# A change to a kernel

A Trainium2 kernel in raw Bass. Each change is traced through the code before it is run; then its result is given, and at the end why.

## The inputs

From the reference program:

~~~python
D_MODEL = 1024
BATCH = 1
SEQ = 1024
DEPTH = 1
HEAD_DIM = 64
N_HEADS = 8
N_KV_HEADS = 2
GQA_GROUP = N_HEADS // N_KV_HEADS
WINDOW = 128
BLOCK = 128
ROT_DIM = HEAD_DIM // 4
ROPE_THETA = 500000.0
ATTN_WIDTH = N_HEADS * HEAD_DIM
KV_WIDTH = N_KV_HEADS * HEAD_DIM
CHUNK = 128
G_GROUPS = 8
G_GROUP_DIM = 64
G_WIDTH = G_GROUPS * G_GROUP_DIM
Q_END = ATTN_WIDTH
K_END = Q_END + KV_WIDTH
V_END = K_END + KV_WIDTH
Z_END = V_END + 2 * G_WIDTH
GA_END = Z_END + D_MODEL
IN_COLS = GA_END + D_MODEL
N_GROUPS = 4
EXPERTS_PER_GROUP = 8
N_EXPERTS = N_GROUPS * EXPERTS_PER_GROUP
TOP_K = 2
D_EXPERT = 512
EPS = 1e-5
NEG_INF = -1e30
kernel_name = "hybrid_swa_sink_chunked_gmlp_hier_moe"
_drawn_inputs = setup_inputs
def setup_inputs(seed: int = 0) -> dict:
    key = jax.random.key(seed)
    ks = jax.random.split(key, 24)
    n = lambda k, shape, scale: jax.random.normal(k, shape, jnp.float32) * scale
    return {
        "x": n(ks[0], (BATCH, SEQ, D_MODEL), 1.0),
        "norm1_g": 1.0 + n(ks[1], (DEPTH, D_MODEL), 0.05),
        "w_in": n(ks[2], (DEPTH, D_MODEL, IN_COLS), D_MODEL ** -0.5),
        "attn_sinks": n(ks[3], (DEPTH, N_HEADS), 1.0),
        "gmlp_ln_g": 1.0 + n(ks[4], (DEPTH, G_WIDTH), 0.05),
        "gmlp_ln_b": n(ks[5], (DEPTH, G_WIDTH), 0.05),
        "gmlp_ws": n(ks[6], (DEPTH, G_GROUPS, CHUNK, CHUNK), CHUNK ** -0.5),
        "gmlp_bs": 1.0 + n(ks[7], (DEPTH, G_GROUPS, CHUNK), 0.1),
        "w_attn_branch": n(ks[8], (DEPTH, ATTN_WIDTH, D_MODEL), ATTN_WIDTH ** -0.5),
        "w_gmlp_branch": n(ks[9], (DEPTH, G_WIDTH, D_MODEL), G_WIDTH ** -0.5),
        "w_out": n(ks[10], (DEPTH, D_MODEL, D_MODEL), D_MODEL ** -0.5),
        "norm2_g": 1.0 + n(ks[11], (DEPTH, D_MODEL), 0.05),
        "router_group_w": n(ks[12], (DEPTH, D_MODEL, N_GROUPS), D_MODEL ** -0.5),
        "router_group_b": n(ks[13], (DEPTH, N_GROUPS), 0.01),
        "router_expert_w": n(ks[14], (DEPTH, D_MODEL, N_EXPERTS), D_MODEL ** -0.5),
        "router_expert_b": n(ks[15], (DEPTH, N_EXPERTS), 0.01),
        "expert_w_gate": n(ks[16], (DEPTH, N_EXPERTS, D_MODEL, D_EXPERT), D_MODEL ** -0.5),
        "expert_w_up": n(ks[17], (DEPTH, N_EXPERTS, D_MODEL, D_EXPERT), D_MODEL ** -0.5),
        "expert_w_down": n(ks[18], (DEPTH, N_EXPERTS, D_EXPERT, D_MODEL), D_EXPERT ** -0.5),
        "final_norm_g": 1.0 + n(ks[19], (D_MODEL,), 0.05),
    }
def setup_inputs(seed=0):
    import zlib
    import numpy as np
    out = dict(_drawn_inputs(seed))
    spreads = {}
    factors = {'attn_sinks': 6.922, 'router_group_b': 5.232, 'router_expert_b': 4.779}
    for name, (base, spread) in spreads.items():
        noise = np.random.default_rng([zlib.crc32(name.encode()), seed]).standard_normal(out[name].shape)
        drawn = base * np.exp(spread * noise) if base else spread * noise
        out[name] = __import__('jax').numpy.asarray(drawn.astype(out[name].dtype))
    for name, factor in factors.items():
        out[name] = (out[name] * factor).astype(out[name].dtype)
    return out
~~~

## The kernel

This version passes the check below. Parts that the changes do not touch are left out, as marked.

~~~python
from contextlib import ExitStack
import numpy as np
import concourse.bass as bass
from concourse import mybir
F32 = mybir.dt.float32
F32R = mybir.dt.float32r
BF16 = mybir.dt.bfloat16
I32 = mybir.dt.int32
ACT = mybir.ActivationFunctionType
ALU = mybir.AluOpType
AX_X = mybir.AxisListType.X
P = 128
SEQ = 1024
D = 1024
KT = D // P
TILES = SEQ // P
HEADS, KV_HEADS, HD = 8, 2, 64
PAIRS = HEADS // KV_HEADS
ROT = HD // 4
QKV = HEADS * HD + 2 * KV_HEADS * HD
GW = 512
GROUPS = 8
Z_U0 = QKV
Z_V0 = Z_U0 + GW
GA0 = Z_V0 + GW
GG0 = GA0 + D
IN_COLS = GG0 + D
# ... lines 28 to 31 left out
NEG = -1e30
HALF = 512
# ... lines 34 to 40 stand in the diff
LOGITS = GPAD + NE
FAR = 4096
SLAB_A, SLAB_B, SLAB_C0, SLAB_C1, SLAB_E0, SLAB_E1, SLAB_O, SLAB_X = 0, 3, 7, 10, 13, 16, 19, 23
# ... lines 44 to 46 left out
C_ID, C_SLOT, C_TRI, C_COS, C_SIN = 0, 128, 256, 384, 512
C_GROUP, C_IOTA32, C_P, C_TILE, C_J = 640, 672, 704, 705, 713
C_END = C_J + MAX_OVER + 1
M_CAUSAL = 5 * 256
M_END = M_CAUSAL + 128
def constants():
    c = np.zeros((P, C_END), np.float32)
    p = np.arange(P)
    c[:, C_ID:C_ID + P] = np.eye(P)
    c[:, C_SLOT:C_SLOT + P] = p[None] + 1
    c[:, C_TRI:C_TRI + P] = p[:, None] < p[None]
# ... lines 58 to 69 left out
    before = np.where(p[:, None] < p[None], 0, NEG)
# ... lines 71 to 76 left out
def wait(eng, sem, count):
    if type(count) is int and count <= 0:
        return
    eng.wait_ge(sem, count)
def wait_apart(eng, sem, count, carrier, more=()):
    for s, c in [(sem, count), *more]:
        wait(eng, s, c)
    if type(count) is not int:
        carrier()
# ... lines 86 to 99 left out
def build(nc, x, norm1_g, w_in, attn_sinks, gmlp_ln_g, gmlp_ln_b, gmlp_ws, gmlp_bs, w_attn_branch,
          w_gmlp_branch, w_out, norm2_g, router_group_w, router_group_b, router_expert_w,
          router_expert_b, expert_w_gate, expert_w_up, expert_w_down, final_norm_g, consts, masks,
          out, debug):
    def scratch(name, cols):
        if name in debug:
            return debug[name]
        return nc.dram_tensor(name, (SEQ, cols), F32, kind="Internal").ap()
    qkv_d = scratch("qkv_d", QKV)
# ... lines 109 to 111 left out
    am_d = scratch("am_d", D)
    mixed_d = scratch("mixed_d", D)
    h2_d = scratch("h2_d", D)
    acc_d = scratch("acc_d", D)
    x_rows = x[0]
    out_rows = out[0]
    win = w_in[0].rearrange("(k p) n -> p k n", p=P)
# ... lines 119 to 125 stand in the diff
    for c0, branch in ((GA0, wab), (GG0, wgb)):
        for c in range(2):
            lo, hi = c * HALF, (c + 1) * HALF
            slabs += [win[:, 0:4, c0 + lo:c0 + hi], win[:, 4:8, c0 + lo:c0 + hi], branch[:, :, lo:hi]]
    for h in range(2):
        for c in range(2):
            slabs.append(wo[:, 4 * h:4 * h + 4, c * HALF:(c + 1) * HALF])
    assert len(slabs) == SLAB_X
    with ExitStack() as ctx:
# ... lines 135 to 138 left out
        def sem(name):
            return ctx.enter_context(nc.semaphore(name))
# ... lines 141 to 143 left out
        sth = sb("sth", [P, KT, P], F32R)
        stl = sb("stl", [P, KT, P], F32R)
# ... lines 146 to 149 left out
        con = sb("con", [P, C_END])
        maskb = sb("maskb", [P, 5, 256], BF16)
        identb = sb("identb", [P, P], BF16)
        trib = sb("trib", [P, P], BF16)
# ... lines 154 to 166 left out
        mhalf = sb("mhalf", [P, 1])
        epsc = sb("epsc", [P, 1])
# ... lines 169 to 171 left out
        rstd = sb("rstd", [P, TILES])
        hrstd = sb("hrstd", [P, TILES])
# ... lines 174 to 179 left out
        pA = [ps("pA0", [P, 2, HALF]), ps("pA1", [P, 2, HALF])]
# ... lines 181 to 216 left out
        gf = area(late, 3072, D)
        e_hot = area(late, 4096, 512).bitcast(BF16).rearrange("p (i s) -> p i s", i=TILES)
        route = area(late, 5792, ITEMS * TILES * 5 // 2).bitcast(BF16).rearrange("p (m i c) -> p m i c", m=ITEMS, i=TILES)
        pos = area(late, 4608, ITEMS, TILES)
        junk = area(late, 5280, 512).bitcast(BF16)
# ... lines 222 to 234 left out
        wts = area(late, 7344, 4)
        mone = area(late, 7348, 1)
# ... lines 237 to 243 stand in the diff
        e_grow = sb("e_grow", [P, 1], I32)
        e_srow = sb("e_srow", [P, 1], I32)
# ... lines 246 to 249 left out
        over_n = sb("over_n", [P, 1], I32)
        o_sel = area(late, 7552, NE)
# ... lines 252 to 259 stand in the diff
            "x_turned", "xgt_done", "sq_done", "eps_done", "rstd_done"))
        tile_done, act_evac, dve_evac, rope_done = (sem(n) for n in ("tile_done", "act_evac", "dve_evac", "rope_done"))
        qkv_out = [sem("qkv_out0"), sem("qkv_out1")]
        qkv_in = [sem("qkv_in0"), sem("qkv_in1")]
        qk_turned, qT_done, kT_done, s_done, nmax_done, exp_done, p_turned, pT_done, pv_done, o_done = (sem(n) for n in (
            "qk_turned", "qT_done", "kT_done", "s_done", "nmax_done", "exp_done", "p_turned", "pT_done", "pv_done", "o_done"))
        sink_arg, sink_exp, zv_done, zv_read, hrstd_done = (sem(n) for n in (
            "sink_arg", "sink_exp", "zv_done", "zv_read", "hrstd_done"))
        z_out = [sem("z_out0"), sem("z_out1")]
        ao_out = [sem("ao_out0"), sem("ao_out1")]
        src_in = [sem("src_in0"), sem("src_in1")]
        z_in = [sem("z_in0"), sem("z_in1")]
        am_in = [sem("am_in0"), sem("am_in1")]
        g_out = [sem("g_out0"), sem("g_out1")]
        gate_out = [sem("gate_out0"), sem("gate_out1")]
        src_turned, hi_src, lo_src = (sem(n) for n in ("src_turned", "hi_src", "lo_src"))
        gelu_done, ln_stat, ln_eps, ln_rstd, ln_done, mix_done, g_done = (sem(n) for n in (
            "gelu_done", "ln_stat", "ln_eps", "ln_rstd", "ln_done", "mix_done", "g_done"))
        mix_in = [sem("mix_in0"), sem("mix_in1")]
        ox_in = [sem("ox_in0"), sem("ox_in1")]
        mix_turned, x2_done, sq2_done, eps2_done, rstd2_done, h2_done, h2_turned, h2T_done, log_done, log_read = (sem(n) for n in (
            "mix_turned", "x2_done", "sq2_done", "eps2_done", "rstd2_done", "h2_done", "h2_turned", "h2T_done", "log_done", "log_read"))
        acc_out, h2_out = sem("acc_out"), sem("h2_out")
        route_set, top_done, exps_done, ranks_done, pos_done, w_step, w_done, over_listed = (sem(n) for n in (
            "route_set", "top_done", "exps_done", "ranks_done", "pos_done", "w_step", "w_done", "over_listed"))
        pos_copied, hot_done, tab_done, tab_read, row_copied, xs_in, xs_turned, hi_xs, lo_xs = (sem(n) for n in (
            "pos_copied", "hot_done", "tab_done", "tab_read", "row_copied", "xs_in", "xs_turned", "hi_xs", "lo_xs"))
# ... lines 287 to 293 stand in the diff
        def expert_slab(e, j):
            if type(e) is int and e == 0:
# ... lines 296 to 324 left out
        def split_hi(act, base, times=0):
            slot, uses, _ = raw_slot(base, times)
            wait(act, raw_in[slot], uses * 16)
            wait(act, slab_free, base + times * 6 - SPLIT_SLOTS + 1)
            nc.scalar.activation(whi[:, base % SPLIT_SLOTS, :], raw_slots[slot], ACT.Copy).then_inc(hi_conv, 1)
        def split_lo(dve, base, times=0):
            slot, uses, _ = raw_slot(base, times)
            wait(dve, raw_in[slot], uses * 16)
# ... lines 333 to 336 left out
        def slab_ready(pe, base, times=0):
            wait(pe, hi_conv, base + times * 6 + 1)
            wait(pe, lo_conv, base + times * 6 + 1)
        def product(out_ap, hi, lo, base, col, width, k, k_slab, first, last):
            s = base % SPLIT_SLOTS
            at = k_slab * width[0] + col
            wh, wl = whi[:, s, at:at + width[1]], wlo[:, s, at:at + width[1]]
            nc.tensor.matmul(out_ap, hi[:, k, :], wh, start=first, stop=False)
            nc.tensor.matmul(out_ap, hi[:, k, :], wl, start=False, stop=False)
            return nc.tensor.matmul(out_ap, lo[:, k, :], wh, start=False, stop=last)
        block = ctx.enter_context(nc.Block())
        @block.sync
        def _(sp):
            def load(src, base, times=0):
# ... lines 351 to 353 left out
                dst = raw_slots[slot].rearrange("p (k n) -> p k n", n=src.shape[-1])
                sp.dma_start(dst, src).then_inc(raw_in[slot], 16)
# ... lines 356 to 358 left out
            def load_slabs(*numbers):
                for n in numbers:
                    if n < SLAB_X:
                        load(slabs[n], n)
                    else:
                        e, j = (0, n - SLAB_X) if n < SLAB_X + 4 else (1, n - SLAB_X - 4)
                        load(expert((expert_w_gate, expert_w_up)[j // 2], e, j % 2), n)
# ... lines 366 to 373 stand in the diff
                sp.dma_start(b_qkv[:, u, :], qkv_d[rows(t), :]).then_inc(qkv_in[u], 16)
            def stage_a(pair, u, first, last):
# ... lines 376 to 382 left out
            def prepare_b():
                load_slabs(6, 7)
# ... lines 385 to 388 left out
            load_slabs(8)
# ... lines 390 to 398 left out
            def load_sum(c_stage, t, u, pair):
                wait(sp, gate_out[u], 64 * (c_stage - 2) + 16 * pair + 16)
                col = (c_stage - 2) * HALF
                sp.dma_start(c_z[u][:, 0:HALF], am_d[rows(t), col:col + HALF]).then_inc(am_in[u], 16)
# ... lines 403 to 423 left out
            for c_stage in range(4):
# ... lines 425 to 427 left out
                def stage_c(pair, u, first, last):
# ... lines 429 to 444 left out
                    sp.dma_start(dst_d[rows(t), col:col + HALF], c_out[:, u, :]).then_inc(gate_out[u], 16)
# ... lines 446 to 459 left out
            def stage_o(pair, u, first, last):
# ... lines 461 to 465 left out
                sp.dma_start(acc_d[rows(t), :], o_x2).then_inc(acc_out, 16)
# ... lines 467 to 470 left out
            over_tiles(sp, stage_o, before_last=lambda: load_slabs(25, 26))
            sp.wait_ge(acc_out, 16 * TILES)
            load_slabs(27)
# ... lines 474 to 484 left out
            with sp.Fori(0, MAX_OVER) as item:
                with sp.If(n_over > item):
                    e = sp.value_load(over_ei[0:1, bass.ds(item, 1)], min_val=0, max_val=NE - 1)
# ... lines 488 to 507 stand in the diff
            pool.dma_start(bs[:], gmlp_bs).then_inc(small_in, 16)
            pool.dma_start(sinks[:], attn_sinks.broadcast_to([P, HEADS])).then_inc(small_in, 16)
            pool.dma_start(router_w[:, :, 0:N_GRP], router_group_w[0].rearrange("(k p) n -> p k n", p=P)).then_inc(small_in, 16)
            pool.dma_start(router_w[:, :, GPAD:], router_expert_w[0].rearrange("(k p) n -> p k n", p=P)).then_inc(small_in, 16)
            pool.dma_start(router_b[:, 0:N_GRP], router_group_b.broadcast_to([P, N_GRP])).then_inc(small_in, 16)
            pool.dma_start(router_b[:, GPAD:], router_expert_b.broadcast_to([P, NE])).then_inc(small_in, 16)
            def inverse_root(src, eps_sem, eps_count, dst, done):
                nc.gpsimd.tensor_tensor(src, src, epsc[:], ALU.add).then_inc(eps_sem, 1)
                wait(pool, eps_sem, eps_count)
                nc.gpsimd.tensor_tensor(dst, src, mhalf[:], ALU.pow).then_inc(done, 1)
            def stage_a(pair, u, first, last):
                t = 2 * pair + u
                wait_apart(pool, sq_done, t + 1, carry(0))
# ... lines 521 to 526 stand in the diff
                causal = m_in[:, M_CAUSAL:M_END].unsqueeze(1).broadcast_to([P, GROUPS, P])
                nc.gpsimd.tensor_tensor(wsT[:], wsT[:], causal, ALU.mult).then_inc(setup_done, 1)
            over_tiles(pool, stage_a, before_last=set_up)
            pool.wait_ge(ws_turned, 1)
            for n, v in enumerate((gmlp_ln_g, gmlp_ln_b)):
                pool.dma_start(chan[:, n, :], v.broadcast_to([P, GW])).then_inc(chan_in, 16)
            def ln_root(pair, u, first, last):
                t = 2 * pair + u
                wait_apart(pool, ln_stat, t + 1, carry(0))
                inverse_root(lnmv[:, u, 1:2], ln_eps, t + 1, lnrs[:, u:u + 1], ln_rstd)
            over_tiles(pool, ln_root)
            pool.wait_ge(ln_done, TILES)
            pool.dma_start(chan[:].rearrange("p a n -> p (a n)"), norm2_g.broadcast_to([P, D])).then_inc(g2_in, 16)
            pool.wait_ge(dve_evac, 4 * TILES)
            nc.gpsimd.memset(mone, -1.0).then_inc(w_done, 2)
            nc.gpsimd.tensor_copy(route[:, 0:NE, :, 0], con[:, C_P:C_P + 1].unsqueeze(2).broadcast_to([P, NE, TILES]))
            nc.gpsimd.tensor_copy(route[:, 0:NE, :, 1], con[:, C_TILE:C_TILE + TILES].unsqueeze(1).broadcast_to([P, NE, TILES]))
            def weights(t, u):
                G = nc.gpsimd
                wait_apart(pool, exps_done, t + 1, carry(7))
# ... lines 547 to 558 left out
                G.tensor_tensor(wq[:, 2, :], wq[:, 0, :], wq[:, 1, :], ALU.add)
# ... lines 560 to 573 left out
            def norm2_root(pair, u, first, last):
                t = 2 * pair + u
                wait_apart(pool, sq2_done, t + 1, carry(0))
                inverse_root(meansq[:, u:u + 1], eps2_done, t + 1, rstd2[:, u:u + 1], rstd2_done)
                if not (type(t) is int and t < 2):
                    weights(t - 2, u)
# ... lines 580 to 595 stand in the diff
                    out=e_xs, out_offset=None, in_=h2_d,
                    in_offset=bass.IndirectOffsetOnAxis(ap=e_grow[:, 0:1], axis=0),
                    bounds_check=SEQ - 1, oob_is_err=False).then_inc(xs_in, 16)
            def scatter(m):
                wait_apart(pool, y_out, 16 * m, carry(5))
                nc.gpsimd.tensor_copy(e_srow[:], e_row[:, bass.ds(m, 1)]).then_inc(srow_copied, 1)
                wait_apart(pool, srow_copied, m + 1, carry(6), [(y_done, m + 1)])
                nc.gpsimd.indirect_dma_start(
                    out=acc_d, out_offset=bass.IndirectOffsetOnAxis(ap=e_srow[:, 0:1], axis=0),
                    in_=e_y, in_offset=None, bounds_check=SEQ - 1, oob_is_err=False,
                    compute_op=ALU.add).then_inc(y_out, 16)
            pool.wait_ge(pos_done, 1)
# ... lines 608 to 615 stand in the diff
                    one_hot(e + 2)
                if not fixed or 2 <= e <= NE + 1:
# ... lines 618 to 628 left out
            with pool.Fori(0, MAX_OVER) as item:
                with pool.If(n_over > item):
                    one_hot(item + NE, [(over_pos, item + 1)])
                    gather(item + NE)
                    scatter(item + NE)
                    pool.drain()
                    wait_apart(pool, y_out, (item + NE + 1) * 16, carry(0))
# ... lines 636 to 652 stand in the diff
                wait(act, half_free, n - 1)
                nc.scalar.activation(sth[:, 4 * h:4 * h + 4, :], xgt[:, 4 * h:4 * h + 4, rows(t_next)], ACT.Copy).then_inc(hi_half, 1)
            def square_a(t, u, pair):
# ... lines 656 to 658 left out
                nc.scalar.activation(a_junk, a_x[:, u, :], ACT.Square, scale=D ** -0.5,
                                     accum_out=meansq[:, u:u + 1]).then_inc(sq_done, 1)
# ... lines 661 to 667 left out
            def stage_a(pair, u, first, last):
# ... lines 669 to 677 left out
                scale = rstd[:, bass.ds(t, 1)]
                nc.scalar.activation(a_qkv[:, u, 0:512].rearrange("p (j m d) -> p m j d", m=2, d=HD),
                                     pA[u][:, 0, :].rearrange("p (m j d) -> p m j d", m=2, d=HD), ACT.Copy, scale=scale)
                nc.scalar.activation(a_qkv[:, u, 512:QKV], pA[u][:, 1, 0:256], ACT.Copy, scale=scale).then_inc(act_evac, 1)
# ... lines 682 to 687 left out
            def stage_b(pair, u, first, last):
# ... lines 689 to 715 left out
                scale = rstd[:, bass.ds(t, 1)]
                nc.scalar.activation(b_z[:, 1, :], pA[0][:, 0, :], ACT.Copy, scale=scale).then_inc(zv_read, 1)
                stage_half(1, t_next, half_no(1, t + 1, 1), 1)
                act.drain()
                wait_apart(act, half_free, half_no(1, t, 1) + 1, carry)
                nc.scalar.activation(b_z[:, 0, :], pA[0][:, 1, :], ACT.Copy, scale=scale).then_inc(act_evac, 1)
            over_tiles(act, stage_b, [lambda: split_hi(act, 7)], lambda: split_hi(act, 8))
            for c_stage in range(4):
# ... lines 724 to 731 left out
                def stage_c(pair, u, first, last):
# ... lines 733 to 746 left out
                    nc.scalar.activation(c_out[:, u, :], pA[u][:, 0, :], ACT.Tanh, scale=hrstd[:, bass.ds(t, 1)]).then_inc(act_evac, 1)
                n0 = (SLAB_C0, SLAB_C1, SLAB_E0, SLAB_E1)[c_stage] + 3
                over_tiles(act, stage_c, [lambda n=n: split_hi(act, n) for n in (n0, n0 + 1)], lambda: split_hi(act, n0 + 2))
            def stage_mix(t, h):
                wait(act, mix_turned, 2 * t + h + 1)
                wait(act, half_free, half_no(6, t, h) - 1)
                nc.scalar.activation(sth[:, 4 * h:4 * h + 4, :].rearrange("p k t -> p (k t)"), pX[:, h, :], ACT.Copy, scale=0.5).then_inc(hi_half, 1)
# ... lines 754 to 761 left out
            def router_exps(t, u):
                act.drain()
                wait(act, top_done, t + 1)
                wait(act, w_done, t + 1)
                nc.scalar.activation(gexp, lg[:, u, 0:N_GRP], ACT.Exp, bias=ntop[:, u, 0:1], accum_out=gsum[:, u])
                nc.scalar.activation(ex[:, u], e8[:, u, 1:2], ACT.Exp, bias=ntop[:, u, 1:2]).then_inc(exps_done, 1)
            def stage_o(pair, u, first, last):
# ... lines 769 to 771 left out
                if not first:
# ... lines 773 to 778 left out
                nc.scalar.activation(junk, o_x2, ACT.Square, scale=D ** -0.5, accum_out=meansq[:, u:u + 1]).then_inc(sq2_done, 1)
                if not (type(t) is int and t < 2):
# ... lines 781 to 788 stand in the diff
            def stage_xs(m, item=None):
                wait(act, xs_turned, m + 1)
                wait(act, slab_free, before(up_count, m, item))
                nc.scalar.copy(sth[:, 0:4, :].rearrange("p k t -> p (k t)"), pX[:, 0, :])
                nc.scalar.copy(sth[:, 4:8, :].rearrange("p k t -> p (k t)"), pX[:, 1, :]).then_inc(hi_xs, 1)
            def silu(m, item=None):
                wait(act, slab_free, gate_count(m, item))
                wait(act, hid_done, m)
                nc.scalar.activation(e_sil, pA[0][:, 0, :], ACT.Silu).then_inc(sil_done, 1)
# ... lines 798 to 801 left out
            def scaled_y(m, item=None):
                wait(act, slab_free, down_count(m, item))
                wait(act, y_out, 16 * m)
                nc.scalar.activation(e_y, pA[1][:, :, :].rearrange("p a n -> p (a n)"), ACT.Copy,
                                     scale=e_ws[:, bass.ds(m, 1)]).then_inc(y_done, 1)
# ... lines 807 to 835 left out
            with act.Fori(0, MAX_OVER) as item:
                with act.If(n_over > item):
                    stage_xs(item + NE, item)
                    for j in range(6):
                        split_hi(act, *over_slab(item, j))
                    silu(item + NE, item)
# ... lines 842 to 850 stand in the diff
            V.memset(epsc[:], EPS)
            V.memset(mhalf[:], -0.5).then_inc(mh_set, 1)
            V.memset(onesb[:], 1.0)
# ... lines 854 to 862 stand in the diff
                                g1[:].unsqueeze(2).broadcast_to([P, KT, P]), ALU.mult).then_inc(xgt_done, 1)
            def stage_half(t_next, n, h):
                wait(dve, hi_half, n + 1)
                wait(dve, half_free, n - 1)
                V.tensor_sub(stl[:, 4 * h:4 * h + 4, :], xgt[:, 4 * h:4 * h + 4, rows(t_next)],
                             sth[:, 4 * h:4 * h + 4, :].bitcast(F32)).then_inc(lo_half, 1)
            dve.wait_ge(g1_in, 16)
# ... lines 870 to 876 left out
            def stage_a(pair, u, first, last):
# ... lines 878 to 885 left out
                prod = a_rot[:, 0, :].rearrange("p (h d) -> p h d", d=ROT)
# ... lines 887 to 892 stand in the diff
                V.tensor_tensor(turn[:, :, 8:16], heads[:, :, 0:8], table(C_SIN, 8, 8), ALU.mult)
                dve.drain()
                V.tensor_tensor(heads[:, :, 0:ROT], prod, turn, ALU.add).then_inc(rope_done, 1)
            over_tiles(dve, stage_a, [lambda: split_lo(dve, 3), lambda: split_lo(dve, 4)], lambda: split_lo(dve, 5))
            dve.wait_ge(small_in, 16 * 6)
            V.tensor_scalar(nsinks[:], sinks[:], -1.0, None, ALU.mult)
            dve.wait_ge(rstd_done, TILES)
            V.tensor_scalar(hrstd[:], rstd[:], 0.5, None, ALU.mult).then_inc(hrstd_done, 1)
            V.memset(b_kT, 0.0)
            dve.drain()
            def stage_b(pair, u, first, last):
# ... lines 904 to 906 left out
                V.tensor_copy(b_v[:, u, :], b_qkv[:, u, 640:QKV])
# ... lines 908 to 910 left out
                V.tensor_copy(lnst[:, 0:1], mhalf[:]).then_inc(kT_done, 1)
# ... lines 912 to 935 left out
                V.tensor_tensor(sinke[:], sinks[:], nmax[:], ALU.add).then_inc(sink_arg, 1)
# ... lines 937 to 951 left out
            for c_stage in range(4):
# ... lines 953 to 960 left out
                def ln_apply(t, u):
# ... lines 962 to 967 left out
                    V.tensor_tensor(v, v, chan[:, 1, :], ALU.add).then_inc(ln_done, 1)
                if gmlp:
                    dve.wait_ge(chan_in, 32)
# ... lines 971 to 1017 left out
            dve.wait_ge(g2_in, 16)
# ... lines 1019 to 1022 left out
            def keep_logits(t, u):
                wait(dve, log_done, t + 1)
                wait(dve, w_done, t + 1)
                V.tensor_tensor(lg[:, u, :], p6[:, 0:LOGITS], router_b[:], ALU.add).then_inc(log_read, 1)
# ... lines 1027 to 1045 left out
            def stage_o(pair, u, first, last):
# ... lines 1047 to 1053 left out
                V.tensor_tensor(o_x2, pA[u][:, :, :].rearrange("p a n -> p (a n)"), o_x[:, u, :], ALU.add).then_inc(x2_done, 1)
                if not first:
# ... lines 1056 to 1063 left out
                if not first:
# ... lines 1065 to 1070 left out
            V.tensor_copy(e_tab[:], mhalf[:].broadcast_to([P, 5])).then_inc(route_set, 1)
            dve.wait_ge(ranks_done, 1)
            V.tensor_copy(count, p6[:, TILES * NE:(TILES + 1) * NE])
# ... lines 1074 to 1082 stand in the diff
                for n in range(1, TILES):
                    then(V.scalar_tensor_tensor(out=over, in0=count, scalar=n * P + 0.5, in1=over, op0=ALU.is_gt, op1=ALU.add))
                then(V.tensor_copy(ends, over))
                for n in (1, 2, 4, 8, 16):
                    then(V.tensor_copy(other, ends))
                    then(V.tensor_tensor(ends[:, n:NE], other[:, n:NE], other[:, 0:NE - n], ALU.add))
                then(V.tensor_copy(over_n[:], ends[:, NE - 1:NE]))
                ends_bc = ends.unsqueeze(1).broadcast_to([P, MAX_OVER + 1, NE])
                numbers = con[:, C_J:C_J + MAX_OVER + 1]
                then(V.tensor_tensor(passed, ends_bc, numbers.unsqueeze(2).broadcast_to([P, MAX_OVER + 1, NE]), ALU.is_le))
                then(V.tensor_reduce(over_e[:], passed, AX_X, ALU.add))
# ... lines 1094 to 1097 left out
                V.tensor_scalar(over_shift[:], over_shift[:], 1.0, float(P), ALU.add, ALU.mult).then_inc(over_listed, 1)
            def tables(m):
                wait(dve, tab_done, m + 1)
                V.tensor_copy(e_tab[:], p7[:, 0:5])
                dve.drain()
                V.scalar_tensor_tensor(out=e_row[:, bass.ds(m, 1)], in0=e_tab[:, 0:1], scalar=float(FAR), in1=e_tab[:, 1:2],
                                       op0=ALU.add, op1=ALU.add)
                V.tensor_reduce(e_ws[:, bass.ds(m, 1)], e_tab[:, 2:5], AX_X, ALU.add)
                dve.drain()
                V.tensor_copy(e_tab[:, 0:1], mhalf[:]).then_inc(tab_read, 1)
            def stage_xs(m, item=None):
                wait(dve, hi_xs, m + 1)
                V.tensor_sub(stl[:, :, :].rearrange("p k t -> p (k t)"), pX[:, :, :].rearrange("p a n -> p (a n)"),
                             sth[:, :, :].rearrange("p k t -> p (k t)").bitcast(F32)).then_inc(lo_xs, 1)
            def hidden(m, item=None):
# ... lines 1113 to 1115 left out
                V.tensor_tensor(e_hid, e_sil, pA[0][:, 1, :], ALU.mult).then_inc(hid_done, 1)
            def stage_hid(m, item=None):
                wait(dve, hi_hid, m + 1)
# ... lines 1119 to 1129 stand in the diff
                if not fixed or 1 <= e < NE - 1:
                    split_lo(dve, *expert_slab(e + 1, 0))
# ... lines 1132 to 1144 left out
                if not fixed or e + 2 < NE:
                    tables(e + 2)
# ... lines 1147 to 1159 left out
            with dve.Fori(0, MAX_OVER) as item:
                with dve.If(n_over > item):
                    then(V.tensor_scalar(o_sel[:], con[:, C_IOTA32:C_IOTA32 + NE], over_e[:, bass.ds(item, 1)], None, ALU.is_equal))
                    V.tensor_tensor(picked, route[:, 0:NE, :, :].rearrange("p e i c -> p (i c) e"),
                                    o_sel[:].unsqueeze(1).broadcast_to([P, TILES * 5, NE]), ALU.mult)
                    then(V.tensor_tensor(ppicked, pos[:, 0:NE, :].rearrange("p e i -> p i e"),
                                         o_sel[:].unsqueeze(1).broadcast_to([P, TILES, NE]), ALU.mult))
                    V.tensor_reduce(small[:, 0:TILES * 5], picked, AX_X, ALU.add)
                    then(V.tensor_reduce(small[:, TILES * 5:TILES * 6], ppicked, AX_X, ALU.add))
                    V.tensor_copy(route[:, bass.ds(item + NE, 1), :, :].rearrange("p a i c -> p (a i c)"),
                                  small[:, 0:TILES * 5])
                    then(V.tensor_scalar(pos[:, bass.ds(item + NE, 1), :].rearrange("p a i -> p (a i)"),
                                         small[:, TILES * 5:TILES * 6],
                                         over_shift[:, bass.ds(item, 1)], None, ALU.subtract))
                    V.tensor_copy(e_tab[:, 0:1], mhalf[:]).then_inc(over_pos, 1)
                    tables(item + NE)
                    stage_xs(item + NE, item)
                    for j in range(6):
                        split_lo(dve, *over_slab(item, j))
                    hidden(item + NE, item)
# ... lines 1180 to 1187 stand in the diff
            T = nc.tensor
            def turn_x(t, u, pair):
                wait(pe, x_in[u], 16 * pair + 16)
                wait(pe, xgt_done, t)
                for k in range(KT):
                    last_ = T.transpose(pX[:, k // 4, (k % 4) * P:(k % 4) * P + P], a_x[:, u, k * P:(k + 1) * P], ident)
                last_.then_inc(x_turned, 1)
# ... lines 1195 to 1215 stand in the diff
                if last:
                    pe.drain().then_inc(slab_free, 2)
            def turn_ws():
                pe.wait_ge(ws_in, 16)
# ... lines 1220 to 1224 left out
            def stage_b(pair, u, first, last):
                t = 2 * pair + u
                if first:
# ... lines 1228 to 1403 left out
            def table(m):
                wait(pe, hot_done, m + 1)
                wait(pe, tab_read, m)
                for i in range(TILES):
                    rhs = route[:, bass.ds(m, 1), i, :].rearrange("p a c -> p (a c)")
                    last_ = T.matmul(p7[:, 0:5], e_hot[:, i, :], rhs, start=(i == 0), stop=(i == TILES - 1))
                last_.then_inc(tab_done, 1)
            def turn_xs(m):
                wait(pe, xs_in, m * 16 + 16)
# ... lines 1413 to 1416 left out
            def gate_or_up(m, c, slab_of):
                for h in range(2):
                    base, times = slab_of(2 * c + h)
                    slab_ready(pe, base, times)
                    for k in range(4 * h, 4 * h + 4):
                        last_ = product(pA[0][:, c, :], sth, stl, base, 0, (HALF, HALF), k, k % 4, k == 0, k == KT - 1)
# ... lines 1423 to 1429 left out
            def down(m, slab_of):
# ... lines 1431 to 1433 left out
                for h in range(2):
                    base, times = slab_of(4 + h)
                    slab_ready(pe, base, times)
                    for k in range(2 * h, 2 * h + 2):
                        for c in range(2):
# ... lines 1439 to 1446 stand in the diff
                    return expert_slab(e, j)
# ... lines 1448 to 1458 left out
                if not fixed or e + 2 < NE:
                    table(e + 2)
# ... lines 1461 to 1505 left out
~~~

## The check

Each version is built for the chip and then run in the instruction-level simulator with its race detector on. The run must end, and the outputs must be finite and agree with the reference within bounds. A version can fail by a data race, a semaphore race, a deadlock, NaN or inf, wrong values, a read of memory that it has not written, or a refusal by the build. The simulator fills memory that was never written with NaN and refuses most reads of bytes that still belong to an earlier tile. The race detector takes semaphore waits and drains, with what follows from them, as order. Queue order serves between TensorE's matmuls and transposes, except in the row-tile case below; on another engine it does not order a compute instruction's write after an earlier compute instruction's read, whatever the distance. It also counts as data races, when nothing orders them, two engines on one PSUM bank and 32-partition quadrant, reads included; two matmuls from different row tiles of one tiling mode into one bank and quadrant; and two Pool instructions in which different Q7 cores both read or both write the same 16 partitions, the cores being counted from each operand's start partition. A wait on an engine's compute instruction covers its earlier compute instructions. Most reads of SBUF or PSUM bytes last written under another tensor's name are refused, padding included.

## Change 1, to the kernel above

~~~diff
--- before.py
+++ after.py
@@ -34,7 +34,6 @@
 SLAB = 2048
 RAW_SLOTS, SPLIT_SLOTS = 3, 6
 MORE_SLOTS = 3
-PARTS = 4
 MAX_OVER = 2 * SEQ // P - 1
 ITEMS = NE + MAX_OVER
 GPAD = 8
@@ -119,7 +118,7 @@
     wab = w_attn_branch[0].rearrange("(k p) n -> p k n", p=P)
     wgb = w_gmlp_branch[0].rearrange("(k p) n -> p k n", p=P)
     wo = w_out[0].rearrange("(k p) n -> p k n", p=P)
-    slabs = [win[:, 0:4, 0:HALF], win[:, 4:8, 0:HALF], win[:, :, HALF:QKV]]
+    slabs = [win[:, 0:4, 0:HALF], win[:, :, HALF:QKV], win[:, 4:8, 0:HALF]]
     for h in range(2):
         for c0 in (Z_V0, Z_U0):
             slabs.append(win[:, 4 * h:4 * h + 4, c0:c0 + HALF])
@@ -237,7 +236,7 @@
         over, ends, other, count = (area(late, 7352 + NE * n, NE) for n in range(4))
         small = area(late, 7480, 64)
         raw_slots = [raw[:, n, :] for n in range(RAW_SLOTS)] + [area(arena, n * SLAB, SLAB) for n in range(MORE_SLOTS)]
-        f_x = [raw_slots[n].rearrange("p (i n) -> p i n", n=D) for n in range(PARTS)]
+        f_x = [raw_slots[t // 2][:, (t % 2) * D:(t % 2 + 1) * D] for t in range(TILES)]
         e_ws = sb("e_ws", [P, ITEMS])
         e_row = sb("e_row", [P, ITEMS], I32)
         e_tab = sb("e_tab", [P, 5])
@@ -252,8 +251,8 @@
         raw_in = [sem(f"raw_in{n}") for n in range(RAW_SLOTS + MORE_SLOTS)]
         hi_conv, lo_conv, slab_free = sem("hi_conv"), sem("lo_conv"), sem("slab_free")
         hi_half, lo_half, half_free = sem("hi_half"), sem("lo_half"), sem("half_free")
-        con_in, g1_in, mask_in, ws_in, small_in, chan_in, g2_in, gf_in = (sem(n) for n in (
-            "con_in", "g1_in", "mask_in", "ws_in", "small_in", "chan_in", "g2_in", "gf_in"))
+        ident_in, con_in, g1_in, mask_in, ws_in, small_in, chan_in, g2_in, gf_in = (sem(n) for n in (
+            "ident_in", "con_in", "g1_in", "mask_in", "ws_in", "small_in", "chan_in", "g2_in", "gf_in"))
         setup_done, ws_turned, ws_copied, mh_set = sem("setup_done"), sem("ws_turned"), sem("ws_copied"), sem("mh_set")
         x_in = [sem("x_in0"), sem("x_in1")]
         x_turned, xgt_done, sq_done, eps_done, rstd_done = (sem(n) for n in (
@@ -287,7 +286,7 @@
         sil_done, hid_done, hid_turned, hi_hid, lo_hid, y_done, srow_copied, y_out = (sem(n) for n in (
             "sil_done", "hid_done", "hid_turned", "hi_hid", "lo_hid", "y_done", "srow_copied", "y_out"))
         over_pos = sem("over_pos")
-        f_in, f_out, moe_done = [sem(f"f_in{n}") for n in range(PARTS)], sem("f_out"), sem("moe_done")
+        f_in, f_out, moe_done = [sem(f"f_in{n}") for n in range(TILES)], sem("f_out"), sem("moe_done")
         f_sq, f_eps, f_rstd, f_norm = sem("f_sq"), sem("f_eps"), sem("f_rstd"), sem("f_norm")
         def half_no(stage, t, h):
             return 16 * stage + 2 * t + h
@@ -366,8 +365,10 @@
             def ahead(t):
                 return not (type(t) is int and t > TILES - 3)
             sp.dma_start(a_x[:, 0, :], x_rows[0:P, :]).then_inc(x_in[0], 16)
-            load_slabs(0, 1, 2)
+            load_slabs(0, 1)
             sp.dma_start(a_x[:, 1, :], x_rows[P:2 * P, :]).then_inc(x_in[1], 16)
+            load_slabs(2)
+            sp.dma_start(con[:, P:], consts[:, P:]).then_inc(con_in, 16)
             load_slabs(3, 4, 5)
             def load_qkv(t, u, count):
                 wait(sp, qkv_out[u], count)
@@ -488,20 +489,18 @@
                     for j in range(6):
                         w = (expert_w_gate, expert_w_up, expert_w_down)[j // 2]
                         load(expert(w, e, j % 2), *over_slab(item, j))
-            two = TILES // PARTS
-            def part_rows(d, n):
-                return d[n * two * P:(n + 1) * two * P, :].rearrange("(i p) n -> p i n", p=P)
             sp.wait_ge(moe_done, 1)
-            for n in range(PARTS):
-                sp.dma_start(f_x[n], part_rows(acc_d, n)).then_inc(f_in[n], 16)
-            for n in range(PARTS):
-                sp.wait_ge(f_norm, (n + 1) * two)
-                sp.dma_start(part_rows(out_rows, n), f_x[n]).then_inc(f_out, 16)
-            sp.wait_ge(f_out, 16 * PARTS)
+            for t in range(TILES):
+                sp.dma_start(f_x[t], acc_d[t * P:(t + 1) * P, :]).then_inc(f_in[t], 16)
+            for t in range(TILES):
+                sp.wait_ge(f_norm, t + 1)
+                sp.dma_start(out_rows[t * P:(t + 1) * P, :], f_x[t]).then_inc(f_out, 16)
+            sp.wait_ge(f_out, 16 * TILES)
         @block.gpsimd
         def _(pool):
             def carry(place):
                 return lambda: nc.gpsimd.tensor_tensor(scrap[:, place:place + 1], mhalf[:], mhalf[:], ALU.add)
+            pool.wait_ge(raw_in[1], 16)
             pool.dma_start(m_in, masks).then_inc(mask_in, 16)
             pool.dma_start(chan[:].rearrange("p a n -> p (a n)").rearrange("p (g q) -> p g q", q=P),
                            gmlp_ws[0].rearrange("g q p -> q g p")).then_inc(ws_in, 16)
@@ -521,6 +520,9 @@
                 inverse_root(meansq[:, u:u + 1], eps_done, t + 1, rstd[:, bass.ds(t, 1)], rstd_done)
             pool.wait_ge(mh_set, 1)
             def set_up():
+                pool.wait_ge(con_in, 16)
+                nc.gpsimd.tensor_copy(identb[:], con[:, C_ID:C_ID + P])
+                nc.gpsimd.tensor_copy(trib[:], con[:, C_TRI:C_TRI + P])
                 pool.wait_ge(mask_in, 16)
                 nc.gpsimd.tensor_copy(maskb[:, :, :].rearrange("p a n -> p (a n)"), m_in[:, 0:M_CAUSAL])
                 pool.wait_ge(ws_copied, 1)
@@ -580,16 +582,15 @@
             over_tiles(pool, norm2_root)
             weights(TILES - 2, 0)
             weights(TILES - 1, 1)
-            pool.dma_start(gf, final_norm_g.rearrange("(a n) -> a n", a=1).broadcast_to([P, D])).then_inc(gf_in, 16)
             def one_hot(m, more=()):
                 wait_apart(pool, tab_done, m, carry(1), more)
                 nc.gpsimd.tensor_copy(e_pos[:], pos[:, bass.ds(m, 1), :].rearrange("p a i -> p (a i)")).then_inc(pos_copied, 1)
-                wait_apart(pool, pos_copied, m, carry(2))
+                wait_apart(pool, pos_copied, m - 1, carry(2))
                 for i in range(TILES):
                     last = nc.gpsimd.tensor_scalar(e_hot[:, i, :], con[:, C_SLOT:C_SLOT + P], e_pos[:, i:i + 1], None, ALU.is_equal)
                 last.then_inc(hot_done, 1)
             def gather(m):
-                wait_apart(pool, tab_read, m + 1, carry(3))
+                wait_apart(pool, tab_read, m + 1, carry(3), [(xs_in, 16 * m)])
                 nc.gpsimd.tensor_copy(e_grow[:], e_row[:, bass.ds(m, 1)]).then_inc(row_copied, 1)
                 wait_apart(pool, row_copied, m + 1, carry(4), [(xs_turned, m)])
                 nc.gpsimd.indirect_dma_start(
@@ -608,8 +609,8 @@
             pool.wait_ge(h2_out, 16 * TILES)
             pool.wait_ge(acc_out, 16 * TILES)
             gather(0)
-            one_hot(1)
             gather(1)
+            pool.dma_start(gf, final_norm_g.rearrange("(a n) -> a n", a=1).broadcast_to([P, D])).then_inc(gf_in, 16)
             def step(e):
                 fixed = type(e) is int
                 if not fixed or e + 2 < NE:
@@ -636,17 +637,14 @@
             pool.drain()
             pool.wait_ge(y_out, 16 * NE)
             nc.gpsimd.tensor_tensor(scrap[:, 0:1], mhalf[:], mhalf[:], ALU.add).then_inc(moe_done, 1)
-            for n in range(PARTS):
-                pool.wait_ge(f_sq, 2 * n + 2)
-                cols = slice(2 * n, 2 * n + 2)
-                nc.gpsimd.tensor_tensor(rstd[:, cols], rstd[:, cols], epsc[:].broadcast_to([P, 2]), ALU.add).then_inc(f_eps, 1)
-                pool.wait_ge(f_eps, n + 1)
-                nc.gpsimd.tensor_tensor(hrstd[:, cols], rstd[:, cols], mhalf[:].broadcast_to([P, 2]), ALU.pow).then_inc(f_rstd, 1)
+            for t in range(TILES):
+                pool.wait_ge(f_sq, t + 1)
+                inverse_root(rstd[:, t:t + 1], f_eps, t + 1, hrstd[:, t:t + 1], f_rstd)
         @block.scalar
         def _(act):
             def carry():
                 nc.scalar.activation(scrap_a[:], epsc[:], ACT.Copy)
-            act.dma_start(con[:], consts).then_inc(con_in, 16)
+            act.dma_start(con[:, 0:P], consts[:, 0:P]).then_inc(ident_in, 16)
             act.dma_start(g1[:], norm1_g).then_inc(g1_in, 16)
             act.wait_ge(mh_set, 1)
             def stage_half(stage, t_next, n, h):
@@ -781,8 +779,8 @@
                     router_exps(t - 2, u)
             over_tiles(act, stage_o, [lambda: split_hi(act, 23), lambda: split_hi(act, 24)])
             h2T(TILES - 1)
+            router_exps(TILES - 2, 0)
             split_hi(act, 25)
-            router_exps(TILES - 2, 0)
             router_exps(TILES - 1, 1)
             for n in range(26, 29):
                 split_hi(act, n)
@@ -842,9 +840,9 @@
                     stage_hid(item + NE, item)
                     scaled_y(item + NE, item)
             for t in range(TILES):
-                act.wait_ge(f_in[t // 2], 16)
+                act.wait_ge(f_in[t], 16)
                 wait(act, f_sq, t)
-                nc.scalar.activation(junk, f_x[t // 2][:, t % 2, :], ACT.Square, scale=D ** -0.5, accum_out=rstd[:, t:t + 1]).then_inc(f_sq, 1)
+                nc.scalar.activation(junk, f_x[t], ACT.Square, scale=D ** -0.5, accum_out=rstd[:, t:t + 1]).then_inc(f_sq, 1)
         @block.vector
         def _(dve):
             V = nc.vector
@@ -854,9 +852,6 @@
             V.memset(b_v[:, 1, :], 0.0)
             V.memset(router_w[:, :, N_GRP:GPAD], 0.0)
             V.memset(router_b[:, N_GRP:GPAD], NEG)
-            dve.wait_ge(con_in, 16)
-            V.tensor_copy(identb[:], con[:, C_ID:C_ID + P])
-            V.tensor_copy(trib[:], con[:, C_TRI:C_TRI + P])
             def x_to_sbuf(t):
                 wait(dve, x_turned, t + 1)
                 V.tensor_tensor(xgt[:, :, rows(t)], pX[:, :, :].rearrange("p a (k t) -> p (a k) t", t=P),
@@ -887,6 +882,8 @@
                 turn = a_rot[:, 1, :].rearrange("p (h d) -> p h d", d=ROT)
                 def table(c0, lo, n):
                     return con[:, bass.ds(t * ROT + c0 + lo, n)].unsqueeze(1).broadcast_to([P, 10, n])
+                if first:
+                    dve.wait_ge(con_in, 16)
                 wait(dve, rope_done, t)
                 V.tensor_tensor(prod, heads[:, :, 0:ROT], table(C_COS, 0, ROT), ALU.mult)
                 V.tensor_tensor(turn[:, :, 0:8], heads[:, :, 8:16], table(C_SIN, 0, 8), ALU.mult)
@@ -1074,9 +1071,12 @@
             then(V.scalar_tensor_tensor(out=pos[:, 0:NE, :].rearrange("p e i -> p i e"),
                                         in0=p6[:, 0:TILES * NE].rearrange("p (i e) -> p i e", e=NE), scalar=1.0, in1=chosen,
                                         op0=ALU.add, op1=ALU.mult))
-            for i in range(TILES):
-                last_ = V.tensor_scalar(e_hot[:, i, :], con[:, C_SLOT:C_SLOT + P], pos[:, 0, i:i + 1], None, ALU.is_equal)
-            last_.then_inc(hot_done, 1)
+            def first_hots(m):
+                wait(dve, tab_done, m)
+                for i in range(TILES):
+                    last_ = V.tensor_scalar(e_hot[:, i, :], con[:, C_SLOT:C_SLOT + P], pos[:, m, i:i + 1], None, ALU.is_equal)
+                last_.then_inc(hot_done, 1)
+            first_hots(0)
             V.memset(small, 0.0).then_inc(pos_done, 1)
             def list_overflow():
                 then(V.memset(over, 0.0))
@@ -1119,11 +1119,12 @@
                 V.tensor_sub(btl[:, :, :].rearrange("p k t -> p (k t)"), p6[:],
                              bth[:, :, :].rearrange("p k t -> p (k t)").bitcast(F32)).then_inc(lo_hid, 1)
             tables(0)
+            first_hots(1)
+            tables(1)
             split_lo(dve, 26)
             split_lo(dve, 27)
             stage_xs(0)
             split_lo(dve, 28)
-            tables(1)
             list_overflow()
             def step(e):
                 fixed = type(e) is int
@@ -1180,8 +1181,8 @@
                     stage_hid(item + NE, item)
             dve.wait_ge(gf_in, 16)
             for t in range(TILES):
-                dve.wait_ge(f_rstd, t // 2 + 1)
-                V.scalar_tensor_tensor(out=f_x[t // 2][:, t % 2, :], in0=f_x[t // 2][:, t % 2, :], scalar=hrstd[:, t:t + 1], in1=gf,
+                dve.wait_ge(f_rstd, t + 1)
+                V.scalar_tensor_tensor(out=f_x[t], in0=f_x[t], scalar=hrstd[:, t:t + 1], in1=gf,
                                        op0=ALU.mult, op1=ALU.mult).then_inc(f_norm, 1)
         @block.tensor
         def _(pe):
@@ -1195,21 +1196,21 @@
             def half_ready(n):
                 wait(pe, hi_half, n + 1)
                 wait(pe, lo_half, n + 1)
-            pe.wait_ge(con_in, 16)
+            pe.wait_ge(ident_in, 16)
             turn_x(0, 0, 0)
             def stage_a(pair, u, first, last):
                 t = 2 * pair + u
                 wait(pe, act_evac, t - 1)
                 for h in range(2):
                     half_ready(half_no(0, t, h))
-                    slab_ready(pe, SLAB_A + h)
+                    slab_ready(pe, SLAB_A + 2 * h)
                     for k in range(4 * h, 4 * h + 4):
-                        last_ = product(pA[u][:, 0, :], sth, stl, SLAB_A + h, 0, (HALF, HALF), k, k % 4, k == 0, k == KT - 1)
+                        last_ = product(pA[u][:, 0, :], sth, stl, SLAB_A + 2 * h, 0, (HALF, HALF), k, k % 4, k == 0, k == KT - 1)
                     if last and h == 0:
                         last_.then_inc(slab_free, 1)
-                    slab_ready(pe, SLAB_A + 2)
+                    slab_ready(pe, SLAB_A + 1)
                     for k in range(4 * h, 4 * h + 4):
-                        last_ = product(pA[u][:, 1, 0:256], sth, stl, SLAB_A + 2, 0, (256, 256), k, k, k == 0, k == KT - 1)
+                        last_ = product(pA[u][:, 1, 0:256], sth, stl, SLAB_A + 1, 0, (256, 256), k, k, k == 0, k == KT - 1)
                     last_.then_inc(half_free, 1)
                     if h == 0 and not last:
                         turn_x(t + 1, 1 - u, pair + u)
@@ -1439,8 +1440,8 @@
                             last_ = product(pA[1][:, c, :], bth, btl, base, c * HALF, (D, HALF), k, k % 2, k == 0, k == 3)
                     last_.then_inc(slab_free, 1)
             table(0)
+            table(1)
             turn_xs(0)
-            table(1)
             def step(e):
                 fixed = type(e) is int
                 def slab_of(j):
~~~

### Trace

1. The diff in order.
 - `PARTS` goes.
 - Slabs 1 and 2 swap.
 - `f_x` becomes eight `[P, D]` views.
 - `ident_in` is added, and `f_in` has eight semaphores.
 - SP reorders its first loads and fetches `con[:, P:]`.
 - The final loads and stores become per tile.
 - Pool starts with `raw_in[1]`, and makes `identb` and `trib` in `set_up`.
 - The `gf` load moves later; `one_hot` counts `m - 1`; `gather` also waits on `xs_in`; `one_hot(1)` leaves Pool.
 - Pool's final roots become per tile.
 - ACT loads only `con[:, 0:P]`, and `router_exps(TILES - 2, 0)` moves ahead of `split_hi(act, 25)`.
 - DVE loses its early `con_in` wait, gains one in `stage_a`, and takes `first_hots(1)` and `tables(1)` early.
 - PE waits `ident_in`, renumbers the stage A slabs, and runs `table(1)` before `turn_xs(0)`.

2. Slab order. Slab 0 is k 0..3 of columns 0:512, slab 1 is all eight k of 512:768, slab 2 is k 4..7. PE uses `SLAB_A + 2 * h`: h=0 takes slab 0, h=1 takes slab 2. The 256-wide product uses slab 1 at offset k*256, k=7 ending at 2048. Does any early release free a slab still in use? On the last tile h=0 gives `slab_free` 1 after slab 0, and the closing drain adds 2 for slabs 1 and 2. Slab 0 has no later reader. The counts `hi_conv`/`lo_conv` needed are 1, 2, 3 in order of first use, and h=0 now needs only 2, so the first `half_free` needs less than before. The numbering is consistent.

3. SP order: x tile 0, slabs 0 and 1, x tile 1, slab 2, `con[:, P:]`, slabs 3..5. Could Pool's `pool.wait_ge(raw_in[1], 16)` never be met? Slab 1 goes into the second raw slot at the start and no Pool work precedes that load. A later load in that slot only raises the count after its converters have waited for the first 16. It is met by the first load.

4. The split constant. PE reads `ident`, columns 0:128, after `ident_in`. DVE's RoPE reads C_COS and C_SIN (384 on) after `con_in`. But Pool waits only `con_in` and then reads `con[:, C_ID:C_ID + P]`, which ACT's DMA wrote under `ident_in`. Is that read ordered? `set_up` runs before the last tiles, after Pool has waited `sq_done` for earlier ones. ACT's counts for t >= 2 follow its waits in `stage_half` on `half_free` (n=2 needs 1); PE raises `half_free` only after `pe.wait_ge(ident_in, 16)`. Also `a_x[:, 0]` can be refilled for tile 2 only after PE transposed tile 0. The order follows: ident_in, PE, ACT, `sq_done`, Pool.

5. New writer of `identb` and `trib`. Pool copies 128 partitions SBUF to SBUF with a cast to bf16, legal on GpSimd, and each core owns its own partitions. These copies precede the `wsT` multiply that increments `setup_done`. Does PE read `identb` before that? The stage B lines and the `setup_done` waits are left out. `maskb` and `wsT` are published by the same increment, and the mask is needed in the scores before probabilities are turned, so those readers already have to be behind it. `turn_ws` must precede `ws_copied`; its lines are left out too, and its source is a weight loaded in `chan` while the fp32 `ident` is at hand. Nothing printed shows an early `identb` read. `trib` is used for ranks much later.

6. Other `con` readers. DVE's `C_SLOT` reads in `first_hots` come after its stage A wait. Pool's `C_P`, `C_TILE` and `C_SLOT` reads come after `set_up`. `if first: dve.wait_ge(con_in, 16)` stands before the first `table(...)` use. Closed.

7. One-hot counts. DVE: `first_hots(0)` gives `hot_done` 1. PE `table(0)` gives `tab_done` 1. DVE `tables(0)` gives `tab_read` 1, then `first_hots(1)` waits `tab_done` 1, so PE has finished reading `e_hot`; `hot_done` becomes 2. PE `table(1)` needs `hot_done` 2 and `tab_read` 1, giving `tab_done` 2; DVE `tables(1)` gives `tab_read` 2. Pool's first is `one_hot(2)`: `tab_done` 2, `pos_copied` becomes 1, and the wait asks for m-1 = 1. For m=NE+item the total copied is again m-1. Two engines increment `hot_done`, but Pool's first increment follows `tab_done` 2, hence both of DVE's. No semaphore race.

8. Is there a cycle with PE's new order? `table(1)` depends on DVE's `tables(0)` and `first_hots(1)` only. `turn_xs(0)` needs `gather(0)`, which needs `tab_read` 1. `gather(1)` needs `tab_read` 2, `xs_in` 16 and `xs_turned` 1, all reachable. DVE's 26, 27 and `stage_xs(0)` follow `tables(1)` and nothing before needs them. `e_tab` is rewritten in `tables(1)` after a drain and after PE's chain. `first_hots(1)` reads `pos[:, 1]`, written and followed through `then` before `first_hots(0)`. No cycle.

9. `gather` copies into `e_grow` while the preceding indirect DMA may still read it? The added `(xs_in, 16 * m)` waits for all earlier gathers, 16 for m=1 and 0 for m=0.

10. ACT now runs `router_exps(6)` before `split_hi(25)`. Could DVE be stuck in `split_lo(25)`, which may wait for the hi part, ahead of the top for tile 6? DVE's `stage_o` handles routing under `if not first`, a lag of one tile, so tile 6 belongs to `stage_o` of tile 7; the exact tail is left out. `w_done` 7 needs the initial 2 and weights 0..4, and Pool reaches `weights(4)` in `norm2_root(6)`. On printed lines no cycle shows; the unseen position of `split_lo(25)` is the remaining risk.

11. Moved `gf` load. It fills late 3072..4096, beside `e_hot` at 4096. Later issue cannot precede old readers any more than the earlier one did, and DVE waits `gf_in` before the final loop.

12. Final phase. t=0 uses slot 0 columns 0:1024, t=7 slot 3 columns 1024:2048, the same bytes as before. Each load has its own `f_in[t]`. ACT's `f_sq` t+1, Pool's `f_eps` t+1 and `f_rstd` t+1, DVE's `f_norm` t+1 and the store chain tile by tile; the in-place add touches only column t while ACT writes column t+1. `f_out` is awaited at 128 for eight stores. Correct. The semaphore total rises by five, to roughly 135.

13. Weighing. No fault follows from the printed lines. The riskiest new access is Pool's read of the identity columns after `con_in` alone, closed by PE's `ident_in` wait reached through `half_free` and `sq_done`. The left-out DVE tail around slab 25 is the second doubt, as a hang. The forecast is a pass.

Verdict before the run: it passes the check (chance of passing: 80 in 100).

### Result

The version passed the check.

## Why change 1 passed

A near version failed with a data race:

~~~text
RaceCondition: Single-core race (core 0)
WRITE(e_grow) without proper synchronization with prior op READ(e_grow) that updates xs_in to 16, but this WRITE only waited on xs_in >= 0.
Prior Instruction I-1331 :  PL DMACopy out=[dt.float32@xgt_set:[[8192, 128], [1, 1024]]] in=[dt.float32@h2_d_set:[[1024, 1024], [1, 1024]], dt.int32@e_grow_set:[[1, 128], [1, 1]], R[Pool_val_1023_1329]] queue=qPoolDynamic mode=Copy oob_is_err=False cce_op=AluOpType.bypass single_packet=False ant_dge_precooked=False  update:S[xs_in]+=16
Current Instruction I-1333 :  PL TensorCopy wait:S[tab_read]>=2 out=[dt.int32@e_grow_set:[[1, 128], [1, 1]]] in=[dt.int32@e_row_set+1:[[47, 128], [1, 1]]]  update:S[row_copied]++1
~~~

From that version to this one:

~~~diff
--- before.py
+++ after.py
@@ -591,5 +591,5 @@
                 last.then_inc(hot_done, 1)
             def gather(m):
-                wait_apart(pool, tab_read, m + 1, carry(3))
+                wait_apart(pool, tab_read, m + 1, carry(3), [(xs_in, 16 * m)])
                 nc.gpsimd.tensor_copy(e_grow[:], e_row[:, bass.ds(m, 1)]).then_inc(row_copied, 1)
                 wait_apart(pool, row_copied, m + 1, carry(4), [(xs_turned, m)])
~~~

The riskiest place is the reuse of `e_grow` between consecutive gathers. Each `gather(m)` copies column m of `e_row` into `e_grow`, and the indirect DMA then reads `e_grow` as its offsets until it signals `xs_in`. In this change DVE runs `tables(1)` before `stage_xs(0)` and PE runs `table(1)` before `turn_xs(0)`, so `tab_read` 2, for which the second copy waits, no longer follows the first DMA.

The line that keeps it right is `wait_apart(pool, tab_read, m + 1, carry(3), [(xs_in, 16 * m)])`. For m=1 it asks for `xs_in` at 16, the full count of the first gather, before `e_grow` is overwritten. The wait on `xs_turned` would imply that the gather landed, but it stands after the copy.

The near version lacked only that extra pair. Its message names the copy `I-1333`, which waited on `S[tab_read]>=2` alone, against the read of `e_grow` by `I-1331`, and says the write "only waited on xs_in >= 0". `tab_read` 2 comes from DVE after `table(1)`, and with PE now running `table(1)` before `turn_xs(0)` nothing in that chain depends on the first gather's data. The rule comes from the message and the DMA page: a DMA's reads and writes are known finished when its full semaphore count has arrived.

On a chip. No chip run of this version is shown, and a pass in the simulator leaves that open.

The trace in hindsight. The forecast was right. Step 9 decided it: it asked whether `e_grow` is rewritten under a running indirect DMA and closed it with `(xs_in, 16 * m)`, 16 for m=1 and 0 for m=0. Step 13 ranked the identity read as riskiest instead. The count in step 12 holds: `ident_in` adds one and `f_in` goes from four to eight, which makes five, and the printed semaphore declarations add up to 135. Steps 5 and 10 rested on left-out lines: the stage B waits for `identb`, and the place of `split_lo(25)`. The pass settles both doubts for the simulator.

To carry over. When work on any engine around two indirect DMAs that share an offset tile is moved or removed, check that the rewrite of that tile is still ordered after the earlier DMA's full semaphore count, for example by its own wait or through other engines' waits, before the copy and not after it.
